# Odd layer's value and gate projections: weight layout, the token-major product helper, and where the mLSTM gates are computed

A Trainium2 kernel in Tile, reviewed for correctness before it was run.

## The reference

~~~python
import jax, jax.numpy as jnp
from jax import lax
import numpy as np
D_MODEL = 2048
BATCH = 1
SEQ = 256
DEPTH = 2
HEAD_DIM = 64
MIX_WIDTH = D_MODEL
A_WIDTH = MIX_WIDTH // 2
A_HEADS = A_WIDTH // HEAD_DIM
A_KV_HEADS = A_HEADS // 4
WINDOW = 128
B_WIDTH = MIX_WIDTH - A_WIDTH
POOL_WINDOWS = (2, 4, 8, 16)
POOL_GROUPS = len(POOL_WINDOWS)
POOL_GW = B_WIDTH // POOL_GROUPS
C_WIDTH = MIX_WIDTH // 2
C_HEADS = 4
C_DV = C_WIDTH // C_HEADS
C_DQK = C_DV // 2
C_CONV = 4
C_CHUNK = 64
FORGET_BIAS = 3.0
D_WIDTH = MIX_WIDTH - C_WIDTH
D_HEADS = D_WIDTH // HEAD_DIM
D_KV_HEADS = D_HEADS // 4
MOBA_BLOCK = 256
MOBA_TOPK = 3
MOBA_QCHUNK = 32
D_FF = 5632
FFN_CONV = 3
NORM_EPS = 1e-6
NEG_INF = -1e30
EVEN_IN = A_WIDTH + 2 * A_KV_HEADS * HEAD_DIM + B_WIDTH
ODD_IN = 2 * C_HEADS * C_DQK + 2 * C_WIDTH + 2 * C_HEADS + D_WIDTH + 2 * D_KV_HEADS * HEAD_DIM
N_EVEN = (DEPTH + 1) // 2
N_ODD = DEPTH // 2
kernel_name = 'hybrid_swa_pool_mlstm_moba_block'
def rms_norm(x, g):
    x32 = x.astype(jnp.float32)
    y = x32 * lax.rsqrt(jnp.mean(x32 * x32, axis=-1, keepdims=True) + NORM_EPS)
    return (y * g.astype(jnp.float32)).astype(x.dtype)
def alibi_slopes(n_heads):
    return jnp.asarray([2.0 ** (-8.0 * (h + 1) / n_heads) for h in range(n_heads)], jnp.float32)
def causal_depthwise_conv(x, w, b):
    K, T = w.shape[0], x.shape[1]
    xp = jnp.pad(x, ((0, 0), (K - 1, 0), (0, 0)))
    y = b
    for j in range(K):
        y = y + xp[:, j:j + T] * w[j]
    return y
def sliding_window_attention(q, k, v, sinks, slopes):
    B, T, H, hd = q.shape
    KV = k.shape[2]
    G = H // KV
    W = WINDOW
    nb = T // W
    qb = q.reshape(B, nb, W, KV, G, hd)
    def band(t):
        tp = jnp.pad(t, ((0, 0), (W, 0), (0, 0), (0, 0))).reshape(B, nb + 1, W, KV, hd)
        return jnp.concatenate([tp[:, :-1], tp[:, 1:]], axis=2)
    kb, vb = band(k), band(v)
    s = jnp.einsum('bnqkgd,bnskd->bnkgqs', qb, kb, preferred_element_type=jnp.float32)
    dist = jnp.arange(W)[:, None] + W - jnp.arange(2 * W)[None, :]
    key_abs = jnp.arange(nb)[:, None] * W + jnp.arange(2 * W)[None, :] - W
    mask = ((dist >= 0) & (dist < W))[None] & (key_abs >= 0)[:, None, :]
    bias = -slopes.reshape(KV, G, 1, 1) * dist.astype(jnp.float32)
    logits = jnp.where(mask[None, :, None, None], s + bias[None, None], NEG_INF)
    sink = jnp.broadcast_to(sinks.astype(jnp.float32).reshape(1, 1, KV, G, 1, 1), logits.shape[:-1] + (1,))
    p = jax.nn.softmax(jnp.concatenate([logits, sink], axis=-1), axis=-1)[..., :-1]
    o = jnp.einsum('bnkgqs,bnskd->bnqkgd', p.astype(v.dtype), vb)
    return o.reshape(B, T, H * hd)
def multiscale_pool_mixer(p, w, b, scale):
    B, T, C = p.shape
    pg = p.reshape(B, T, POOL_GROUPS, POOL_GW).astype(jnp.float32)
    cs = jnp.cumsum(pg, axis=1)
    pos = jnp.arange(1, T + 1, dtype=jnp.float32)
    means = []
    for g, win in enumerate(POOL_WINDOWS):
        c_g = cs[:, :, g]
        lag = jnp.pad(c_g, ((0, 0), (win, 0), (0, 0)))[:, :T]
        means.append((c_g - lag) / jnp.minimum(pos, win)[None, :, None])
    d = (jnp.stack(means, axis=2) - pg).astype(p.dtype)
    y = jnp.einsum('btgc,gcd->btgd', d, w) + b
    return y.reshape(B, T, C) * scale
def mlstm(q, k, v, i_pre, f_pre):
    B, T, H, dqk = q.shape
    dv = v.shape[-1]
    L = C_CHUNK
    nc = T // L
    f32 = jnp.float32
    def chunks(t):
        t = t.astype(f32).reshape((B, nc, L, H) + t.shape[3:])
        return jnp.moveaxis(t, 1, 0).swapaxes(2, 3)
    qs, ks, vs = chunks(q), chunks(k) * (dqk ** -0.5), chunks(v)
    ig = chunks(i_pre)
    lf = chunks(jax.nn.log_sigmoid(f_pre.astype(f32)))
    causal = jnp.tril(jnp.ones((L, L), bool))
    def step(carry, xs):
        C_st, n_st, m = carry
        qc, kc, vc, igc, lfc = xs
        b = jnp.cumsum(lfc, axis=-1)
        logd = jnp.where(causal, b[..., :, None] - b[..., None, :] + igc[..., None, :], -jnp.inf)
        m_inter = m[..., None] + b
        m_row = jnp.maximum(m_inter, jnp.max(logd, axis=-1))
        w_inter = jnp.exp(m_inter - m_row)
        s = jnp.einsum('bhld,bhsd->bhls', qc, kc) * jnp.exp(logd - m_row[..., None])
        num = w_inter[..., None] * jnp.einsum('bhld,bhvd->bhlv', qc, C_st) + jnp.einsum('bhls,bhsv->bhlv', s, vc)
        den = w_inter * jnp.einsum('bhld,bhd->bhl', qc, n_st) + jnp.sum(s, axis=-1)
        h = num / jnp.maximum(jnp.abs(den), jnp.exp(-m_row))[..., None]
        b_last = b[..., -1]
        logw = b_last[..., None] - b + igc
        m_new = jnp.maximum(m + b_last, jnp.max(logw, axis=-1))
        w_old = jnp.exp(m + b_last - m_new)
        ws = jnp.exp(logw - m_new[..., None])
        C_new = w_old[..., None, None] * C_st + jnp.einsum('bhs,bhsv,bhsd->bhvd', ws, vc, kc)
        n_new = w_old[..., None] * n_st + jnp.einsum('bhs,bhsd->bhd', ws, kc)
        return (C_new, n_new, m_new), h
    init = (jnp.zeros((B, H, dv, dqk), f32), jnp.zeros((B, H, dqk), f32), jnp.zeros((B, H), f32))
    _, hs = lax.scan(step, init, (qs, ks, vs, ig, lf))
    return hs.transpose(1, 0, 3, 2, 4).reshape(B, T, H, dv)
def moba_attention(q, k, v, slopes):
    B, T, H, hd = q.shape
    KV = k.shape[2]
    G = H // KV
    BS = MOBA_BLOCK
    QC = MOBA_QCHUNK
    f32 = jnp.float32
    nblk = -(-T // BS)
    Tp = nblk * BS
    pad = ((0, 0), (0, Tp - T), (0, 0), (0, 0))
    q, k, v = jnp.pad(q, pad), jnp.pad(k, pad), jnp.pad(v, pad)
    kb = k.reshape(B, nblk, BS, KV, hd).transpose(0, 3, 1, 2, 4)
    vb = v.reshape(B, nblk, BS, KV, hd).transpose(0, 3, 1, 2, 4)
    k_mean = jnp.mean(kb.astype(f32), axis=3)
    qg = q.reshape(B, Tp, KV, G, hd)
    gate = jnp.einsum('btkgd,bknd->bkgtn', qg.astype(f32), k_mean)
    past = jnp.arange(nblk)[None, :] < (jnp.arange(Tp) // BS)[:, None]
    gate = jnp.where(past, gate, -jnp.inf)
    topk = min(MOBA_TOPK, nblk)
    top_val, top_idx = lax.top_k(gate, topk)
    sel_ok = jnp.isfinite(top_val)
    nqc = Tp // QC
    xs = (qg.reshape(B, nqc, QC, KV, G, hd).transpose(1, 0, 2, 3, 4, 5),
          top_idx.reshape(B, KV, G, nqc, QC, topk).transpose(3, 0, 1, 2, 4, 5),
          sel_ok.reshape(B, KV, G, nqc, QC, topk).transpose(3, 0, 1, 2, 4, 5),
          jnp.arange(nqc) * QC)
    b_ix = jnp.arange(B)[:, None, None, None, None]
    kv_ix = jnp.arange(KV)[None, :, None, None, None]
    offs = jnp.arange(BS)
    slope_sel = slopes.reshape(1, KV, G, 1, 1, 1)
    slope_own = slopes.reshape(1, KV, G, 1, 1)
    def step(args):
        qc, idx, ok, start = args
        qpos = start + jnp.arange(QC)
        kg = kb[b_ix, kv_ix, idx]
        vg = vb[b_ix, kv_ix, idx]
        s_sel = jnp.einsum('bqkgd,bkgqnsd->bkgqns', qc, kg, preferred_element_type=f32)
        pos_sel = idx[..., None] * BS + offs
        s_sel = jnp.where(ok[..., None], s_sel - slope_sel * (qpos[:, None, None] - pos_sel), NEG_INF)
        own = start // BS
        k_own = lax.dynamic_index_in_dim(kb, own, axis=2, keepdims=False)
        v_own = lax.dynamic_index_in_dim(vb, own, axis=2, keepdims=False)
        s_own = jnp.einsum('bqkgd,bksd->bkgqs', qc, k_own, preferred_element_type=f32)
        dist_own = qpos[:, None] - (own * BS + offs)[None, :]
        s_own = jnp.where(dist_own >= 0, s_own - slope_own * dist_own, NEG_INF)
        logits = jnp.concatenate([s_sel.reshape(B, KV, G, QC, topk * BS), s_own], axis=-1)
        p = jax.nn.softmax(logits, axis=-1).astype(v.dtype)
        p_sel = p[..., :topk * BS].reshape(B, KV, G, QC, topk, BS)
        p_own = p[..., topk * BS:]
        return (jnp.einsum('bkgqns,bkgqnsd->bqkgd', p_sel, vg)
                + jnp.einsum('bkgqs,bksd->bqkgd', p_own, v_own))
    out = lax.map(step, xs)
    return out.transpose(1, 0, 2, 3, 4, 5).reshape(B, Tp, H * hd)[:, :T]
def even_mixer(h, w_in, w_out, sinks, pool_w, pool_b, pool_scale, slopes):
    B, T, _ = h.shape
    kvw = A_KV_HEADS * HEAD_DIM
    q, k, v, p = jnp.split(h @ w_in, [A_WIDTH, A_WIDTH + kvw, A_WIDTH + 2 * kvw], axis=-1)
    a = sliding_window_attention(q.reshape(B, T, A_HEADS, HEAD_DIM) * (HEAD_DIM ** -0.5),
                                 k.reshape(B, T, A_KV_HEADS, HEAD_DIM),
                                 v.reshape(B, T, A_KV_HEADS, HEAD_DIM), sinks, slopes)
    bo = multiscale_pool_mixer(p, pool_w, pool_b, pool_scale)
    return jnp.concatenate([a, bo], axis=-1) @ w_out
def odd_mixer(h, w_in, w_out, conv_w, conv_b, gate_b, mh_norm, slopes):
    B, T, _ = h.shape
    kvw = D_KV_HEADS * HEAD_DIM
    sizes = [2 * C_HEADS * C_DQK, C_WIDTH, C_WIDTH, 2 * C_HEADS, D_WIDTH, kvw, kvw]
    qk_c, v_c, o_c, g_c, q_d, k_d, v_d = jnp.split(h @ w_in, np.cumsum(sizes)[:-1].tolist(), axis=-1)
    qk_c = jax.nn.silu(causal_depthwise_conv(qk_c, conv_w, conv_b))
    q_c, k_c = jnp.split(qk_c, 2, axis=-1)
    g_c = g_c + gate_b
    hc = mlstm(q_c.reshape(B, T, C_HEADS, C_DQK), k_c.reshape(B, T, C_HEADS, C_DQK),
               v_c.reshape(B, T, C_HEADS, C_DV), g_c[..., :C_HEADS], g_c[..., C_HEADS:])
    hc = rms_norm(hc, mh_norm.reshape(C_HEADS, C_DV)).astype(h.dtype).reshape(B, T, C_WIDTH)
    hc = hc * jax.nn.sigmoid(o_c)
    hd_out = moba_attention(q_d.reshape(B, T, D_HEADS, HEAD_DIM) * (HEAD_DIM ** -0.5),
                            k_d.reshape(B, T, D_KV_HEADS, HEAD_DIM),
                            v_d.reshape(B, T, D_KV_HEADS, HEAD_DIM), slopes)
    return jnp.concatenate([hc, hd_out], axis=-1) @ w_out
def conv_ffn(h, w_up, conv_w, conv_b, w_down):
    u, g = jnp.split(h @ w_up, 2, axis=-1)
    g = causal_depthwise_conv(g, conv_w, conv_b)
    return (jax.nn.gelu(g, approximate=True) * u) @ w_down
def setup_inputs(seed: int = 0) -> dict:
    key = jax.random.key(seed)
    ks = jax.random.split(key, 25)
    D = D_MODEL
    def nrm(k, shape, s):
        return s * jax.random.normal(k, shape, jnp.float32)
    def gain(k, shape):
        return 1.0 + nrm(k, shape, 0.05)
    return {
        'x': nrm(ks[0], (BATCH, SEQ, D), 1.0),
        'c': nrm(ks[1], (BATCH, D), 1.0),
        'ada_w': nrm(ks[2], (DEPTH, D, 6 * D), D ** -0.5),
        'ada_b': nrm(ks[3], (DEPTH, 6 * D), 0.02),
        'norm_mix_pre': gain(ks[4], (DEPTH, D)),
        'norm_mix_post': gain(ks[5], (DEPTH, D)),
        'norm_ffn_pre': gain(ks[6], (DEPTH, D)),
        'norm_ffn_post': gain(ks[7], (DEPTH, D)),
        'ffn_w_up': nrm(ks[8], (DEPTH, D, 2 * D_FF), D ** -0.5),
        'ffn_conv_w': nrm(ks[9], (DEPTH, FFN_CONV, D_FF), FFN_CONV ** -0.5),
        'ffn_conv_b': nrm(ks[10], (DEPTH, D_FF), 0.02),
        'ffn_w_down': nrm(ks[11], (DEPTH, D_FF, D), D_FF ** -0.5),
        'ev_w_in': nrm(ks[12], (N_EVEN, D, EVEN_IN), D ** -0.5),
        'ev_w_out': nrm(ks[13], (N_EVEN, MIX_WIDTH, D), MIX_WIDTH ** -0.5),
        'ev_sinks': nrm(ks[14], (N_EVEN, A_HEADS), 1.0),
        'ev_pool_w': nrm(ks[15], (N_EVEN, POOL_GROUPS, POOL_GW, POOL_GW), POOL_GW ** -0.5),
        'ev_pool_b': nrm(ks[16], (N_EVEN, POOL_GROUPS, POOL_GW), 0.02),
        'ev_pool_scale': gain(ks[17], (N_EVEN, B_WIDTH)),
        'od_w_in': nrm(ks[18], (N_ODD, D, ODD_IN), D ** -0.5),
        'od_w_out': nrm(ks[19], (N_ODD, MIX_WIDTH, D), MIX_WIDTH ** -0.5),
        'od_conv_w': nrm(ks[20], (N_ODD, C_CONV, 2 * C_HEADS * C_DQK), C_CONV ** -0.5),
        'od_conv_b': nrm(ks[21], (N_ODD, 2 * C_HEADS * C_DQK), 0.02),
        'od_gate_b': jnp.concatenate([nrm(ks[22], (N_ODD, C_HEADS), 0.1),
                                      FORGET_BIAS + nrm(ks[23], (N_ODD, C_HEADS), 0.1)], axis=-1),
        'od_mh_norm': gain(ks[24], (N_ODD, C_WIDTH)),
    }
def reference(x, c, ada_w, ada_b, norm_mix_pre, norm_mix_post, norm_ffn_pre, norm_ffn_post,
              ffn_w_up, ffn_conv_w, ffn_conv_b, ffn_w_down,
              ev_w_in, ev_w_out, ev_sinks, ev_pool_w, ev_pool_b, ev_pool_scale,
              od_w_in, od_w_out, od_conv_w, od_conv_b, od_gate_b, od_mh_norm):
    slopes_a = alibi_slopes(A_HEADS)
    slopes_d = alibi_slopes(D_HEADS)
    c_act = jax.nn.silu(c)
    for layer in range(DEPTH):
        mod = c_act @ ada_w[layer] + ada_b[layer]
        sh_m, sc_m, gt_m, sh_f, sc_f, gt_f = [m[:, None, :] for m in jnp.split(mod, 6, axis=-1)]
        h = rms_norm(x, norm_mix_pre[layer]) * (1.0 + sc_m) + sh_m
        j = layer // 2
        if layer % 2 == 0:
            y = even_mixer(h, ev_w_in[j], ev_w_out[j], ev_sinks[j], ev_pool_w[j], ev_pool_b[j],
                           ev_pool_scale[j], slopes_a)
        else:
            y = odd_mixer(h, od_w_in[j], od_w_out[j], od_conv_w[j], od_conv_b[j], od_gate_b[j],
                          od_mh_norm[j], slopes_d)
        x = x + gt_m * rms_norm(y, norm_mix_post[layer])
        h = rms_norm(x, norm_ffn_pre[layer]) * (1.0 + sc_f) + sh_f
        y = conv_ffn(h, ffn_w_up[layer], ffn_conv_w[layer], ffn_conv_b[layer], ffn_w_down[layer])
        x = x + gt_f * rms_norm(y, norm_ffn_post[layer])
    return x
_drawn_inputs = setup_inputs
def setup_inputs(seed=0):
    import zlib
    import numpy as np
    out = dict(_drawn_inputs(seed))
    spreads = {}
    factors = {'ffn_conv_b': 6.084, 'ev_pool_b': 5.836, 'od_conv_b': 8.0, 'od_mh_norm': 13.896}
    for name, (base, spread) in spreads.items():
        noise = np.random.default_rng([zlib.crc32(name.encode()), seed]).standard_normal(out[name].shape)
        drawn = base * np.exp(spread * noise) if base else spread * noise
        out[name] = __import__('jax').numpy.asarray(drawn.astype(out[name].dtype))
    for name, factor in factors.items():
        out[name] = (out[name] * factor).astype(out[name].dtype)
    return out
~~~

## The kernel before

This version passed the check below.

Parts that the change does not touch are left out, as marked.

~~~python
from contextlib import ExitStack
import numpy as np
import concourse.bass as bass
import concourse.tile as tile
from concourse import mybir
from concourse._compat import with_exitstack
F32 = mybir.dt.float32
F32R = mybir.dt.float32r
AF = mybir.ActivationFunctionType
OP = mybir.AluOpType
AX = mybir.AxisListType
PSUM = bass.MemoryType.PSUM
D = 2048
T = 256
NK = D // 128
FF = 5632
NF = FF // 128
EPS = 1e-6
FAR = -2.6e32
FF_CHUNKS = ((0, 12), (12, 12), (24, 12), (36, 8))
SLOTS = (3, 2)
EARLY = (3, 8, 13, 18, 23, 28, 33)
ATAG = "aw"
GR = 37
N_FIRST = 24, 4
ADA_0 = 48
ADA_FIRST = 1.0
ADA_MID = 0.75
ADA_LATE = 0.5
PRE = 4
SPLITS = 4
TAIL = 2
DIAG = 4
MARK = 2
MARKED = 4
QUIET = 1
PACE_0 = (2, 2, 2, 2, 1.5, 1, 1, 0.5)
POOL_PUSH = (2, 2, 2, 2)
EV_ORDER = (0, 1, 2, 3, 4), (3, 4, 2, 0, 1)
ADA_PACE = (0.65, 0.35, 0.2)
SH_M, SC_M, GT_M, SH_F, SC_F, GT_F = range(6)
M_ADA = [(0, s, b) for b in range(4, NK) for s in (SC_M, SH_M)]
DVE_ADA = ([(0, s, b) for b in range(NK) for s in (SC_F, SH_F)] + [(0, GT_F, b) for b in range(NK)]
           + [(1, s, b) for s in (SC_M, SH_M, GT_M, SC_F, SH_F, GT_F) for b in range(NK)])
STREAM = [None] * (NK - 1) + [(0, GT_M, NK - 1)] + DVE_ADA
PAIRS = [(8 * t + j, 8 * t + 4 + j) for t in range(2) for j in range(4)]
HEADS = np.array([64 * h + e for pr in PAIRS for h in pr for e in range(64)])
def cols(v):
    return v.reshape(-1, 128).T
def w_tiles(w):
    k, m = w.shape
    return w.reshape(k // 128, 128, m // 128, 128).transpose(2, 1, 0, 3)
def w_halves(w):
    k, m = w.shape
    return w.reshape(2, 8, 128, m // 256, 256).transpose(3, 0, 2, 1, 4).reshape(-1, 128, 8, 256)
def w_quarters(w):
    k, m = w.shape
    w = w.reshape(4, 4, 128, m // 512, 4, 128).transpose(0, 3, 2, 4, 1, 5)
    return w.reshape(4, m // 512, 128, 16, 128)
def w_moving(w):
    k, m = w.shape
    return w.reshape(k // 512, 4, 128, m // 512, 512).transpose(3, 0, 2, 1, 4)
def ada_quarter(w):
    return w.reshape(4, 4, 128, 4, 4, 32).transpose(0, 2, 1, 4, 3, 5).reshape(4, 128, 4, 512)
class Smalls:
    def __init__(self):
        self.at, self.n = {}, 0
    def add(self, name, n):
        self.at[name] = (self.n, n)
        self.n += n
SM = Smalls()
for l in range(2):
    SM.add(f"ada_b{l}", 96)
    for nm in ("norm_mix_pre", "norm_mix_post", "norm_ffn_pre", "norm_ffn_post"):
        SM.add(f"{nm}{l}", NK)
    SM.add(f"ffn_w{l}", 3 * NF)
    SM.add(f"ffn_b{l}", NF)
# ... lines 78 to 84 left out
def lay_out(i):
    f = lambda n: np.asarray(i[n])
    a = {}
    a["x"] = f("x")[0]
# ... lines 89 to 91 left out
    aw = f("ada_w")
    sec = lambda l, s: aw[l][:, s * D:(s + 1) * D]
    a["ada_pe"] = np.stack([ada_quarter(sec(0, s)[:, :512]) for s in (SC_M, SH_M)])
    a["ada_g"] = sec(0, GT_M).reshape(D, NK, 4, 32).transpose(0, 2, 1, 3).reshape(NK, 128, D)
    for name, which in (("ada_dve", DVE_ADA), ("ada_m", M_ADA)):
        a[name] = np.stack([sec(l, s)[:, 128 * b:128 * b + 128].T for l, s, b in which])
    ev = f("ev_w_in")[0]
    w = w_quarters(np.concatenate([ev[:, 1024:1280], ev[:, :1024][:, HEADS], ev[:, 1536:], ev[:, 1280:1536]], axis=1))
    v = w[:, 4, :, 8:].reshape(4, 128, 2, 4, 128).swapaxes(2, 3).reshape(4, 128, 8, 128)
    a["ev_first"] = np.concatenate([w, np.concatenate([w[:, 4, :, :8], v], axis=2)[:, None]], axis=1)[:, [0, 1, 2, 3, 5]]
    wo = f("ev_w_out")[0]
    a["ev_out"] = w_moving(np.concatenate([wo[1024:], wo[:1024][HEADS]]))
    a["pool_w"] = f("ev_pool_w")[0].reshape(4, 2, 128, 256).transpose(2, 0, 1, 3)
    od = f("od_w_in")[0]
    a["od_qk"] = w_tiles(od[:, :1024])
    a["od_v"] = w_halves(od[:, 1024:2048])
    a["od_o"] = w_tiles(od[:, 2048:3072])
    g = od[:, 3072:3080]
    z = np.zeros((D, 28), g.dtype)
    a["od_g"] = np.concatenate([g[:, :4], z, g[:, 4:]], axis=1).reshape(NK, 128, 36).transpose(1, 0, 2)
    q = od[:, 3080:4104][:, HEADS]
    a["od_first"] = w_quarters(np.concatenate([od[:, 4104:4360], q[:, :256]], axis=1))
    a["od_q"] = w_tiles(q[:, 256:])
    a["od_vd"] = w_halves(od[:, 4360:4616])
    wo = f("od_w_out")[0]
    a["od_out"] = w_moving(np.concatenate([wo[1024:][HEADS], wo[:1024]]))
    up, dn = f("ffn_w_up"), f("ffn_w_down")
    for l, n in enumerate(N_FIRST):
        pairs = up[l].reshape(D, 2, NF, 128)[:, ::-1, :n // 2].transpose(0, 2, 1, 3).reshape(D, 128 * n)
        a[f"up_first{l}"] = w_quarters(pairs)
    a["up"] = np.stack([w_tiles(up[l]) for l in range(2)])
    a["down"] = np.stack([w_moving(dn[l]) for l in range(2)])
    sm = np.zeros((128, SM.n), np.float32)
    def put(name, v):
        o, n = SM.at[name]
        sm[:, o:o + n] = v
    for l in range(2):
        put(f"ada_b{l}", cols(f("ada_b")[l]))
        for nm in ("norm_mix_pre", "norm_mix_post", "norm_ffn_pre", "norm_ffn_post"):
            put(f"{nm}{l}", cols(f(nm)[l]))
        put(f"ffn_w{l}", np.concatenate([cols(f("ffn_conv_w")[l][j]) for j in range(3)], axis=1))
        put(f"ffn_b{l}", cols(f("ffn_conv_b")[l]))
    put("pool_b", cols(f("ev_pool_b")[0].reshape(-1)))
    put("pool_scale", cols(f("ev_pool_scale")[0]))
    put("sinks", np.broadcast_to(f("ev_sinks")[0], (128, 16)))
    put("od_w", np.concatenate([cols(f("od_conv_w")[0][j]) for j in range(4)], axis=1))
    put("od_b", cols(f("od_conv_b")[0]))
    put("mh", cols(f("od_mh_norm")[0]))
    gb = np.zeros((128, 2), np.float32)
    gb[0:4, 0] = f("od_gate_b")[0][:4]
    gb[0:4, 1] = f("od_gate_b")[0][4:]
    put("gate_b", gb)
    a["smalls"] = sm
    return {k: np.ascontiguousarray(v) for k, v in a.items()}
@with_exitstack
def trunk(ctx: ExitStack, tc: tile.TileContext, A, out):
    nc = tc.nc
    const = ctx.enter_context(tc.tile_pool(name="const", bufs=1))
    wst = ctx.enter_context(tc.tile_pool(name="wst", bufs=4))
    whp = ctx.enter_context(tc.tile_pool(name="whp", bufs=6))
    wlp = ctx.enter_context(tc.tile_pool(name="wlp", bufs=5))
    gr = ctx.enter_context(tc.tile_pool(name="gr", bufs=GR))
    sml = ctx.enter_context(tc.tile_pool(name="sml", bufs=4))
    pp = ctx.enter_context(tc.tile_pool(name="pp", bufs=8, space=PSUM))
    ALL = slice(None)
    def granule(dt=F32, shape=(128, 2, T)):
        return gr.tile(list(shape), dt, name="g", tag="g")
    def half(name, dt=F32):
        return sml.tile([128, T], dt, name=name, tag="t", bufs=4)
    def bank(shape):
        return pp.tile(list(shape), F32, name="ps", tag="ps")
    smalls = const.tile([128, SM.n], F32, name="smalls")
    c_col = const.tile([128, NK], F32, name="c_col")
    c_rep = const.tile([128, NK, 32], F32, name="c_rep")
    c_row = const.tile([128, D], F32, name="c_row")
    X = [const.tile([128, D], F32, name=f"x{t}") for t in range(2)]
    nc.sync.dma_start(c_col, A["c_col"])
    nc.scalar.activation(c_col, c_col, AF.Silu)
    c_parts = [granule(shape=(1, 512)) for _ in range(4)]
    nc.vector.tensor_copy(c_rep, c_col[:, :, None].to_broadcast([128, NK, 32]))
    def x_part(t, c):
        return X[t][:, 512 * c:512 * c + 512]
# ... lines 174 to 176 left out
    ones = const.tile([128, 128], F32, name="ones")
    nc.vector.memset(ones, 1.0)
    ones_r = const.tile([128, 128], F32R, name="ones_r")
    nc.vector.tensor_copy(ones_r, ones)
    ident = const.tile([128, 128], F32, name="ident")
    nc.gpsimd.affine_select(ident, ones, pattern=[[-1, 128]], compare_op=OP.is_equal, fill=0.0,
                            base=0, channel_multiplier=1)
    q_scale = const.tile([128, 8], F32, name="q_scale")
    for t, pr in enumerate(PAIRS):
        for e, h in enumerate(pr):
            nc.gpsimd.memset(q_scale[64 * e:64 * e + 64, t:t + 1], 0.125 * 2.0 ** ((h + 1) / 2))
    eps = const.tile([128, 1], F32, name="eps")
    nc.vector.memset(eps, EPS)
    dist = const.tile([128, 384], F32, name="dist")
    def distances(windowed):
        for q0, cs in ((0, slice(0, 128)), (128, slice(128, 384))):
            n = cs.stop - cs.start
            d = dist[:, cs]
            nc.gpsimd.iota(d, pattern=[[1, n]], base=-q0, channel_multiplier=-1, allow_small_or_imprecise_dtypes=True)
            nc.gpsimd.affine_select(d, d, pattern=[[-1, n]], compare_op=OP.is_ge, fill=FAR,
                                    base=q0, channel_multiplier=1)
            if windowed and q0:
                nc.gpsimd.affine_select(d, d, pattern=[[1, n]], compare_op=OP.is_gt, fill=FAR,
                                        base=128 - q0, channel_multiplier=-1)
        return dist
    after = const.tile([128, T], F32, name="after")
    nc.gpsimd.memset(after, 0.0)
    nc.gpsimd.affine_select(after, after, pattern=[[1, T]], compare_op=OP.is_ge, fill=-1e32,
                            base=0, channel_multiplier=-1)
    class Behind:
# ... lines 207 to 224 left out
        def need(self, l, s, b):
# ... lines 226 to 228 left out
            while self.count < n:
                self.push()
        def fill(self, f):
            self.fillers.append(f)
            return f
# ... lines 234 to 240 left out
    def load(src, shape=(128, NK, 128), tag="w"):
        w = wst.tile(list(shape), F32, name="w", tag=tag, bufs=SLOTS[tag == "a"])
        nc.sync.dma_start(w, src)
        return w
    def split(src, hi, lo):
        nc.scalar.activation(hi, src, AF.Copy)
        nc.vector.tensor_tensor(lo, src, hi.bitcast(F32), op=OP.subtract)
    def load_split(src, shape=(128, NK, 128), later=False):
# ... lines 249 to 251 left out
        def half(i, low_later=False):
            a, b = (n // 2) * i, n if i else n // 2
            hi = whp.tile([128, b - a, shape[2]], F32R, name="whi", tag="whi")
            lo = wlp.tile([128, b - a, shape[2]], F32R, name="wlo", tag="wlo")
# ... lines 256 to 278 left out
        return at
    def mm3(ps, lhs, rhs, first, last, **kw):
        (lh, ll), (rh, rl) = lhs, rhs
        nc.tensor.matmul(ps, lh, rh, start=first, stop=False, **kw)
# ... lines 283 to 289 left out
    class Halves:
        def __init__(self, n=128):
            self.ps = bank((128, 2, T))[0:n]
        def add(self, w, act):
            for k in range(NK):
                nc.tensor.matmul(self.ps.rearrange("p a b -> p (a b)"), w(k)[0], act(k).both, start=k == 0, stop=False,
# ... lines 296 to 299 left out
        def total(self, to=None):
            low = sml.tile([128, T], F32, name="low", tag="p", bufs=6)[0:self.ps.shape[0]] if to is None else to
# ... lines 302 to 304 left out
        def scaled(self, to, scale):
            nc.scalar.activation(to, self.ps[:, 1, :], AF.Copy, scale=scale)
            nc.vector.scalar_tensor_tensor(to, self.ps[:, 0, :], scale, to, op0=OP.mult, op1=OP.add)
            return to
    def product(src, act):
        w = load_split(src)
        p = Halves()
        p.add(w, act)
        return p
    def first_products(name, norm, pre, between):
# ... lines 315 to 319 left out
        PS = [acc[m // 2][:, m % 2, :] for m in range(4 * groups)]
        for q in range(4):
            W = list(pre) if q == 0 else []
            W += [load_split(A[name][q, g]) for g in range(len(W), groups)]
            for g in range(groups):
                for i in range(16):
# ... lines 326 to 328 left out
                    mm3(PS[4 * g + m], W[g](4 * m + k), norm.tile(4 * q + k),
                        q + k == 0 and m % 2 == 0, q == 3 and k == 3, skip_group_check=True)
                    if i % 4 == 3:
                        between(q, 4 * g + i // 4)
        return PS
    def first_of_all(norm, between):
        fixed = [bank((128, 2, T)) for _ in range(4)]
        held = [granule() for _ in range(6)]
        for q in range(4):
            norm.scale(slice(4 * q, 4 * q + 4))
            for k in range(4 * q, 4 * q + 4):
                norm.tile(k)
            for n, g in enumerate(EV_ORDER[q == 3]):
                W = load_split(A["ev_first"][q, g])
                for h in range(2):
                    stay = g < 2
                    ps = fixed[2 * g + h] if stay else bank((128, 2, T))
                    for k in range(4):
                        act = norm.tile(4 * q + k)
                        for j in range(2):
                            flags = (k == 0 and j == 0 and not (stay and q), k == 3 and not (stay and q < 3))
                            if (g, h) == (4, 1):
                                mm3(ps[:, j, :], tok(act, j), W(8 + 2 * k, 2), *flags, skip_group_check=True)
                            else:
                                mm3(ps[:, j, :], W(8 * h + 4 * j + k), act, *flags, skip_group_check=True)
                        between(q, 8 * n + 4 * h + k)
                    if not stay:
                        to = held[2 * g - 4 + h]
                        if q == 0:
                            nc.scalar.activation(to, ps, AF.Copy)
                        else:
                            nc.vector.tensor_tensor(to, ps, to, op=OP.add)
        return [t[:, j, :] for t in fixed + held for j in range(2)], held[5]
    def first_halves(name, norm, pre, between):
        groups = A[name].shape[1] // 2
        n = 4 * groups
        def banks():
            acc = [bank((128, 2, T)) for _ in range(n // 2)]
            return acc, [acc[m // 2][:, m % 2, :] for m in range(n)]
        def part(PS, g, q, last, W=None):
            W = W or load_split(A[name][q, g])
            for i in range(16):
                m, k = 2 * (i // 8) + i % 2, i // 2 % 4
                mm3(PS[4 * (g % groups) + m], W(4 * m + k), norm.tile(4 * q + k),
                    q + k == 0 and m % 2 == 0, k == 3 and q == last, skip_group_check=True)
        def quarter(q):
            norm.scale(slice(4 * q, 4 * q + 4))
            for k in range(4 * q, 4 * q + 4):
                norm.tile(k)
        norm.scale(slice(0, 4))
        norm.tiles(0, 4)
        pre[0](-1)
        acc, PS = banks()
        for q in range(2):
            if q:
                quarter(q)
            for g in range(groups):
                part(PS, g, q, 1, pre[g] if q == 0 and g < len(pre) else None)
                between()
        held = []
        for a in acc:
            h = granule()
            nc.scalar.activation(h, a, AF.Copy)
            held += [h[:, 0, :], h[:, 1, :]]
        acc, PS = banks()
# ... lines 394 to 403 left out
        for g in range(groups):
            acc = [bank((128, 2, T)) for _ in range(2)]
            PS = {4 * g + m: acc[m // 2][:, m % 2, :] for m in range(4)}
            W = [load_split(A[name][q, g]) for q in (2, 3)]
            for q in (2, 3):
                for k in range(4):
                    for m in range(4):
                        mm3(PS[4 * g + m], W[q - 2](4 * m + k), norm.tile(4 * q + k),
                            q + k == 2 and m % 2 == 0, q == 3 and k == 3, skip_group_check=True)
            for m in PS:
                nc.vector.tensor_tensor(held[m], PS[m], held[m], op=OP.add)
            yield {m: held[m] for m in PS}
    def drain(g):
        for _ in g:
            pass
    def tok(a, t):
        return tuple(p[:, 128 * t:128 * t + 128] for p in a)
    def product_tok(srcs, act, dst):
        ps = [bank((128, 256)) for _ in range(2)]
        for h, src in enumerate(srcs):
            w = load_split(src, (128, 8, 256))
            for k in range(8):
                for t in range(2):
                    mm3(ps[t], tok(act(8 * h + k), t), w(k), h + k == 0, h == 1 and k == 7)
        for t in range(2):
            nc.scalar.activation(dst[:, t, :], ps[t], AF.Copy)
    def chain(*gens):
        for g in gens:
            yield from g
    mod = {(l, s): const.tile([128, NK], F32, name=f"mod{l}{s}") for l in range(2) for s in range(6)}
    ada_b = lambda l, s: sm(f"ada_b{l}", s * NK, NK)
    def ada_first():
        for i, s in enumerate((SC_M, SH_M)):
            ps = bank((128, 4, 32))
            for k4 in range(4):
                w = load(A["ada_pe"][i, k4], (128, 4, 512), ATAG[k4 % 2])
                for r in range(4):
                    k = 4 * k4 + r
                    for j in range(4):
                        nc.tensor.matmul(ps[32 * j:32 * j + 32], c_rep[:, k, :], w[:, r, 128 * j:128 * j + 128],
                                         start=k == 0, stop=k == NK - 1, tile_position=(0, 32 * j))
                if k4 < 3:
                    yield
            tr = sml.tile([128, 4, 32], F32, name="tr", tag="t", bufs=4)
# ... lines 448 to 450 left out
    def ada_gate():
        ps = bank((128, 512))
        for k in range(NK):
            w = load(A["ada_g"][k], (128, 1, D), "a")
            for j in range(4):
                nc.tensor.matmul(ps[32 * j:32 * j + 32, :], c_rep[:, k, :], w[:, 0, 512 * j:512 * j + 512],
                                 start=k == 0, stop=k == NK - 1, tile_position=(0, 32 * j))
            if k < NK - 1:
                yield
        for i in range(2):
            c = slice(8 * i, 8 * i + 8)
            tr = sml.tile([128, 8, 32], F32, name="tr", tag="t", bufs=4)
# ... lines 463 to 473 left out
    def rstd(ss):
        st = sml.tile([128, 2], F32, name="r2", tag="r2", bufs=6)
        m, r = st[:, 0:1], st[:, 1:2]
        nc.vector.tensor_reduce(m, ss, axis=AX.X, op=OP.add)
        root = nc.scalar.activation(m, m, AF.Sqrt, bias=eps, scale=1.0 / D)
        nc.vector.reciprocal(r, m)
        return r, root
    def sums():
        return sml.tile([128, 2, 4], F32, name="ss", tag="ss", bufs=4)
    def square_sum(src, acc):
        nc.scalar.activation(granule(shape=(128, 512)), src, AF.Square, accum_out=acc)
    class Norm:
        def __init__(self, l, sc, sh, gain):
            self.ss = sums()
            self.r, self.diag, self.scaled = [], [], {}
            self.s = sml.tile([128, NK], F32, name="s", tag="s", bufs=2)
# ... lines 490 to 492 left out
        def token_tile(self, t):
            r, root = rstd(self.ss[:, t, :])
            d = sml.tile([128, 128], F32, name="diag", tag="diag", bufs=2)
            last = nc.vector.tensor_scalar(d, ident, r, None, op0=OP.mult)
            self.diag.append(d)
            self.r.append(r)
            behind.marks, behind.marked, behind.splits = [root.ins, last.ins], MARKED, SPLITS
        def scale(self, c):
# ... lines 501 to 503 left out
        def quarter(self, q):
            self.scale(slice(4 * q, 4 * q + 4))
            for k in range(4 * q, 4 * q + 4):
                self.tile(k)
        def tile(self, k):
            if k not in self.H:
                self.tiles(k, k + 1)
            return self.H[k]
        def tiles(self, k0, k1):
            PS = {k: bank((128, T)) for k in range(k0, k1)}
            for t in range(2):
                for k, ps in PS.items():
                    to = ps[:, 128 * t:128 * t + 128]
                    if k < DIAG:
                        nc.tensor.matmul(to, X[t][:, 128 * k:128 * k + 128], self.diag[t], start=True, stop=True)
                    else:
                        q, at = k // 4, 128 * (k % 4)
                        if (t, q) not in self.scaled:
                            self.scaled[t, q] = granule(shape=(128, 512))
                            nc.scalar.activation(self.scaled[t, q], x_part(t, q), AF.Copy, scale=self.r[t])
                        nc.tensor.transpose(to, self.scaled[t, q][:, at:at + 128], ident)
# ... lines 525 to 533 left out
    def preload_sqrt(src):
        d = sml.tile([128, 1], F32, name="d", tag="d", bufs=1)
        nc.scalar.activation(d, src, AF.Sqrt)
    class Post:
        def __init__(self, l, gt, gain, then, norm):
            self.l, self.gt, self.gain, self.then, self.norm = l, gt, gain, then, norm
            self.Y = {}
            self.ss = sums()
        def gates(self):
            behind.need(self.l, self.gt, NK - 1)
            a = sml.tile([128, NK], F32, name="a", tag="a", bufs=1)
            ar = sml.tile([128, 2, NK], F32R, name="ar", tag="ar", bufs=1)
# ... lines 546 to 582 left out
        def finish(self, t):
# ... lines 584 to 591 left out
            if self.norm:
                self.norm.token_tile(t)
    def product_rows(srcs, acts, post, c, first, last):
        if last and c == 3:
            behind.pace = 0
# ... lines 597 to 640 left out
    def scores(q, kz, mask, h, sink):
# ... lines 642 to 644 left out
        p = sml.tile([128, 384], F32, name="p", tag="p", bufs=6)
        st = sml.tile([128, 8], F32, name="st", tag="st", bufs=4)
# ... lines 647 to 668 left out
    def attention(Q, kz, v, mask, sinks, mix):
        P = None
        for t in range(len(PAIRS) + 1):
            while len(Q) <= min(t, len(PAIRS) - 1):
                yield
            PT = []
            if t:
                for p in P:
# ... lines 677 to 679 left out
                    PT.append(sml.tile([128, 384], F32, name="pt", tag="p", bufs=6))
                    nc.scalar.activation(PT[-1], ps, AF.Copy)
            if t < len(PAIRS):
                P = [scores(Q[t], kz[h // 4], mask, h, None if sinks is None else sinks(h)) for h in PAIRS[t]]
# ... lines 684 to 705 left out
    def new_mix():
        M = {}
# ... lines 708 to 712 left out
        return mix
    def tiles(name):
        a = A[name]
        return [a[i] for i in range(a.shape[0])]
    def project_out(name, mix, post):
        for c in range(4):
            product_rows([A[name][c, q] for q in range(4)], [mix(k) for k in range(NK)], post, c, True, True)
        return post
    def pool_consts():
        t = const.tile([128, 16], F32, name="pos")
        nc.gpsimd.iota(t, pattern=[[1, 16]], base=1, channel_multiplier=0, allow_small_or_imprecise_dtypes=True)
        r = const.tile([128, 4, 16], F32, name="rec")
        for g in range(4):
# ... lines 726 to 728 left out
    def pool_tile(g, ps, rec):
        pd = sml.tile([128, 16 + T], F32, name="pd", tag="p", bufs=6)
        nc.gpsimd.memset(pd[:, 0:16], 0.0)
        nc.scalar.activation(pd[:, 16:], ps, AF.Copy)
        s = pd
        for i in range(g + 1):
            n, lag = (2 << i) - 1, 1 << i
            z = sml.tile([128, 16 + T], F32, name="pz", tag="p", bufs=6)
# ... lines 737 to 743 left out
    def pool_group(g, ds, pw, mix):
        for m in range(2):
            ps = bank((128, T))
            for k in range(2):
                nc.tensor.matmul(ps, pw[:, g, k, 128 * m:128 * m + 128], ds[k], start=k == 0, stop=k == 1)
            j = 2 * g + m
            y = half("py")
            nc.vector.tensor_scalar(y, ps, sm("pool_b", j), sm("pool_scale", j), op0=OP.add, op1=OP.mult)
            split(y, *mix(j))
    def even_layer():
# ... lines 754 to 762 left out
        for i in range(4):
            ps = bank((128, 512))
            nc.tensor.matmul(ps, ones[0:1, :], c_parts[i], start=True, stop=True)
            nc.scalar.activation(c_row[:, 512 * i:512 * i + 512], ps, AF.Silu)
        norm = Norm(0, SC_M, SH_M, "norm_mix_pre0")
# ... lines 768 to 772 left out
        def between(q, g):
            if q < 3 and g in EARLY:
                next(quarters[q + 1])
            if q < 3 and g == 39:
                drain(quarters[q + 1])
        PS, v = first_of_all(norm, between)
        kz = key_halves(PS[0:2])
        Q = Copies()
        Q = [Q.copy(ps, scale=q_scale[:, t:t + 1]) for t, ps in enumerate(PS[2:8])]
        for t, ps in enumerate(PS[8:10]):
            nc.scalar.activation(ps, ps, AF.Copy, scale=q_scale[:, 6 + t:7 + t])
            Q.append(ps)
        rec = pool_consts()
        pw = load(A["pool_w"], (128, 4, 2, 256))
        mix = new_mix()
        behind.pace = PACE_0[0]
        att = behind.fill(attention(Q, kz, v, distances(True), lambda h: sm("sinks", h), lambda t: mix(8 + t)))
        for g in range(4):
            pool_group(g, [pool_tile(g, PS[10 + 2 * g + e], rec) for e in range(2)], pw, mix)
            next(att)
            for _ in range(POOL_PUSH[g]):
                behind.push()
        post = Post(0, GT_M, "norm_mix_post0", "up_first0", Norm(0, SC_F, SH_F, "norm_ffn_pre0"))
        for half in range(2):
            if half:
                behind.drain(att)
            for c in range(4):
                behind.pace = PACE_0[4 * half + c]
                k = 8 * half
                product_rows([A["ev_out"][c, 2 * half + q] for q in range(2)], [mix(k + i) for i in range(8)],
                             post, c, not half, bool(half))
        return post
    def gate_rows(act):
        w = load_split(A["od_g"], (128, NK, 36))
        p = Halves(36)
        p.add(w, act)
        raw = granule(shape=(128, T))
        nc.gpsimd.memset(raw, 0.0)
        p.total(raw[0:36, :])
        return raw
    def gates(raw, res):
        pf = bank((128, T))
        nc.tensor.matmul(pf[0:4, :], ident[:, 32:36], raw, start=True, stop=True)
        fi = granule()
        f, i = fi[0:4, 0, :], fi[0:4, 1, :]
        gb = sm("gate_b")
        nc.vector.tensor_scalar(f, pf[0:4, :], gb[0:4, 1:2], None, op0=OP.add)
        nc.vector.tensor_scalar(i, raw[0:4, :], gb[0:4, 0:1], None, op0=OP.add)
        ea = granule()
        e, lf = ea[0:4, 0, :], ea[0:4, 1, :]
        nc.scalar.activation(e, f, AF.Abs)
        nc.scalar.activation(e, e, AF.Exp, scale=-1.0)
        nc.scalar.activation(e, e, AF.Ln, bias=1.0)
        nc.vector.scalar_tensor_tensor(lf, f, 0.0, e, op0=OP.min, op1=OP.subtract)
        bm = granule()
        zero, b = bm[0:4, 0, :], bm[0:4, 1, :]
        nc.vector.memset(zero, 0.0)
        nc.vector.tensor_tensor_scan(b, lf, zero, 0.0, op0=OP.add, op1=OP.add)
        gm = granule()
        nc.gpsimd.memset(gm, 0.0)
        ib = granule(shape=(128, T))
        nc.gpsimd.memset(ib, 0.0)
        nc.vector.tensor_tensor(ib[0:4, :], i, b, op=OP.subtract)
        nc.vector.tensor_tensor_scan(gm[0:4, 0, :], ib[0:4, :], zero, 0.0, op0=OP.max, op1=OP.max)
        nc.vector.tensor_tensor(gm[0:4, 1, :], b, gm[0:4, 0, :], op=OP.add)
        yield
        yield
        pc = bank((128, 2, 4))
        for t in range(2):
            nc.tensor.matmul(pc[:, t, :], ib[:, 128 * t:128 * t + 128], ident[:, 0:4], start=True, stop=True)
        ibc = sml.tile([128, 2, 4], F32, name="ibc", tag="ibc", bufs=1)
        nc.vector.tensor_copy(ibc, pc)
        res += [gm, ibc]
    def mlstm(QK, V, gates, done):
        W, FL, NUM, SUM = {}, {}, {}, {}
        keep = Copies()
        while len(gates) < 2:
            yield
        gm, ibc = gates
        def weights(h):
            q, k = QK[h], QK[4 + h]
            sel = sml.tile([128, 128], F32, name="sel", tag="t", bufs=4)
            nc.vector.tensor_scalar(sel, ones, ident[:, h:h + 1], None, op0=OP.mult)
            pg = bank((128, 2, T))
            nc.tensor.matmul(pg, sel, gm, start=True, stop=True)
            w = sml.tile([128, 384], F32, name="wd", tag="p", bufs=6)
            nc.vector.scalar_tensor_tensor(w[:, 0:256], pg[:, 0, :], -1.0, after, op0=OP.mult, op1=OP.add)
# ... lines 860 to 864 left out
            nc.scalar.activation(FL[h], pg[:, 1, :], AF.Exp, scale=-1.0)
            ps = bank((128, 384))
            nc.tensor.matmul(ps[:, 0:256], k[:, 0:128], q, start=True, stop=True)
            nc.tensor.matmul(ps[:, 256:384], k[:, 128:256], q[:, 128:256], start=True, stop=True)
            nc.vector.scalar_tensor_tensor(w, ps, 128.0 ** -0.5, w, op0=OP.mult, op1=OP.mult)
            W[h] = w
        def values(h):
            w, fl = W[h], FL[h]
            pd = bank((128, T))
            nc.tensor.matmul(pd, ones, w[:, 0:256], start=True, stop=False)
            nc.tensor.matmul(pd[:, 128:256], ones, w[:, 256:384], start=False, stop=True)
            den = half("den")
            nc.scalar.activation(den, pd, AF.Abs)
            nc.vector.tensor_tensor(fl, den, fl, op=OP.max)
            nc.vector.reciprocal(fl, fl)
            NUM[h] = granule()
            SUM[h] = granule()
            for m in range(2):
                pn = bank((128, T))
                vs = lambda t: V[h][:, t, 128 * m:128 * m + 128]
                nc.tensor.matmul(pn, vs(0), w[:, 0:256], start=True, stop=False)
                nc.tensor.matmul(pn[:, 128:256], vs(1), w[:, 256:384], start=False, stop=True)
                nc.vector.tensor_tensor(NUM[h][:, m, :], pn, fl, op=OP.mult)
                nc.scalar.activation(SUM[h][:, m, :], NUM[h][:, m, :], AF.Square)
        def squares(h):
            pr = bank((128, T))
            for m in range(2):
                nc.tensor.matmul(pr, ones, SUM[h][:, m, :], start=m == 0, stop=m == 1)
            SUM[h] = keep.copy(pr)
        for i in range(6):
# ... lines 895 to 903 left out
        for h in range(4):
# ... lines 905 to 907 left out
            nc.vector.tensor_tensor(NUM[h], NUM[h], ms[:, None, :].to_broadcast([128, 2, T]), op=OP.mult)
            done.append(NUM[h])
            if h % 2:
                yield
    def odd_layer(norm, pre):
        def between(q, g):
            if q == 1:
                behind.pace = ADA_PACE[1]
        PS = first_products("od_first", norm, pre, between)
        act = norm.tile
        kz = key_halves(PS[:2])
        Q = []
        qc = Copies()
        for ps in PS[2:]:
            Q.append(qc.copy(ps, scale=q_scale[:, len(Q):len(Q) + 1]))
        v = granule()
        product_tok(tiles("od_vd"), act, v)
        mix = new_mix()
        att = behind.fill(attention(Q, kz, v, distances(False), None, mix))
        for src in tiles("od_q"):
            Q.append(product(src, act).scaled(qc.new(), q_scale[:, len(Q):len(Q) + 1]))
        G = []
        gate = behind.fill(gates(gate_rows(act), G))
        keep = Copies()
        QK = []
        for t, src in enumerate(tiles("od_qk")):
            ps = product(src, act).total()
            z = keep.new()
            cw = lambda j: sm("od_w", 8 * j + t)
            nc.scalar.activation(z, ps, AF.Identity, scale=cw(3), bias=sm("od_b", t))
            for lag in (1, 2, 3):
                nc.vector.scalar_tensor_tensor(z[:, lag:], ps[:, :T - lag], cw(3 - lag), z[:, lag:],
                                               op0=OP.mult, op1=OP.add)
            QK.append(z)
        behind.drain(gate)
        for z in QK:
            nc.scalar.activation(z, z, AF.Silu)
        src = tiles("od_v")
        C, V = [], []
        mem = behind.fill(mlstm(QK, V, G, C))
        for h in range(4):
            v = granule()
            product_tok(src[2 * h:2 * h + 2], act, v)
            V.append(v)
        behind.drain(att)
        O = Copies()
        os = []
        post = Post(1, GT_M, "norm_mix_post1", "up_first1", Norm(1, SC_F, SH_F, "norm_ffn_pre1"))
        def finish(t):
            c, o = C[t // 2][:, t % 2, :], os[t]
            nc.vector.scalar_tensor_tensor(c, c, sm("mh", t), o, op0=OP.mult, op1=OP.mult)
            split(c, *mix(8 + t))
        n = 0
        for t, src in enumerate(tiles("od_o")):
            os.append(O.new())
            nc.scalar.activation(os[t], product(src, act).total(os[t]), AF.Sigmoid)
            while n < t and n // 2 < len(C):
                finish(n)
                n += 1
# ... lines 967 to 971 left out
    def ffn(l, norm, pre):
        act = norm.tile
        then = (None, None) if l else ("od_first", Norm(1, SC_M, SH_M, "norm_mix_pre1"))
        post = Post(l, GT_F, f"norm_ffn_post{l}", *then)
# ... lines 976 to 978 left out
        def gated(f, pg, pu):
            if isinstance(pg, Halves):
                pg = pg.total()
            z = half("z")
            nc.scalar.activation(z, pg, AF.Identity, scale=cw(2, f), bias=sm(f"ffn_b{l}", f))
# ... lines 984 to 986 left out
            nc.scalar.activation(z, z, AF.Gelu_apprx_tanh)
            if isinstance(pu, Halves):
                pu = pu.total()
            nc.vector.tensor_tensor(z, pu, z, op=OP.mult)
            g = granule(F32R)
            split(z, g[:, 0, :], g[:, 1, :])
            return g[:, 0, :], g[:, 1, :]
        for ci, (f0, n) in enumerate(FF_CHUNKS):
            hid, PS = {}, []
            if ci == 0:
# ... lines 997 to 1012 left out
                else:
                    PS = first_products("up_first1", norm, pre, quarter_way)
            for f in range(f0, f0 + n):
# ... lines 1016 to 1019 left out
                else:
                    pg = product(up[NF + f], act)
                    pu = product(up[f], act)
                hid[f] = gated(f, pg, pu)
            hid = [hid[f] for f in range(f0, f0 + n)]
# ... lines 1025 to 1034 left out
def kernel(**inputs):
# ... lines 1036 to 1039 left out
    for name, a in lay_out(inputs).items():
        arrays[f"in_{name}_dram"] = a
        aps[name] = nc.dram_tensor(f"in_{name}_dram", a.shape, mybir.dt.from_np(a.dtype), kind="ExternalInput").ap()
    out = nc.dram_tensor("out_0_dram", (T, D), F32, kind="ExternalOutput").ap()
# ... lines 1044 to 1048 left out
~~~

## The change

The change folds the eight mLSTM gate columns into the MoBA value projection, so gates no longer need a weight load and product of their own. A 264-column token-major product yields both, and the small gate block is turned to gate-major rows by a matmul against the identity. The mLSTM values are projected two heads at a time with 512-column moving weights, which halves the number of stationary activation loads. `product_tok` now takes a list of weight parts with their k ranges and returns its two PSUM banks for the caller to evacuate.

~~~diff
--- before.py
+++ after.py
@@ -35,8 +35,9 @@
 MARKED = 4
 QUIET = 1
 PACE_0 = (2, 2, 2, 2, 1.5, 1, 1, 0.5)
 POOL_PUSH = (2, 2, 2, 2)
+VD_PARTS = (0, 6), (6, 12), (12, 16)
 EV_ORDER = (0, 1, 2, 3, 4), (3, 4, 2, 0, 1)
 ADA_PACE = (0.65, 0.35, 0.2)
 SH_M, SC_M, GT_M, SH_F, SC_F, GT_F = range(6)
 M_ADA = [(0, s, b) for b in range(4, NK) for s in (SC_M, SH_M)]
@@ -49,11 +50,8 @@
     return v.reshape(-1, 128).T
 def w_tiles(w):
     k, m = w.shape
     return w.reshape(k // 128, 128, m // 128, 128).transpose(2, 1, 0, 3)
-def w_halves(w):
-    k, m = w.shape
-    return w.reshape(2, 8, 128, m // 256, 256).transpose(3, 0, 2, 1, 4).reshape(-1, 128, 8, 256)
 def w_quarters(w):
     k, m = w.shape
     w = w.reshape(4, 4, 128, m // 512, 4, 128).transpose(0, 3, 2, 4, 1, 5)
     return w.reshape(4, m // 512, 128, 16, 128)
@@ -103,17 +101,16 @@
     a["ev_out"] = w_moving(np.concatenate([wo[1024:], wo[:1024][HEADS]]))
     a["pool_w"] = f("ev_pool_w")[0].reshape(4, 2, 128, 256).transpose(2, 0, 1, 3)
     od = f("od_w_in")[0]
     a["od_qk"] = w_tiles(od[:, :1024])
-    a["od_v"] = w_halves(od[:, 1024:2048])
+    a["od_v"] = w_moving(od[:, 1024:2048])
     a["od_o"] = w_tiles(od[:, 2048:3072])
-    g = od[:, 3072:3080]
-    z = np.zeros((D, 28), g.dtype)
-    a["od_g"] = np.concatenate([g[:, :4], z, g[:, 4:]], axis=1).reshape(NK, 128, 36).transpose(1, 0, 2)
     q = od[:, 3080:4104][:, HEADS]
     a["od_first"] = w_quarters(np.concatenate([od[:, 4104:4360], q[:, :256]], axis=1))
     a["od_q"] = w_tiles(q[:, 256:])
-    a["od_vd"] = w_halves(od[:, 4360:4616])
+    w = np.concatenate([od[:, 4360:4616], od[:, 3072:3080]], axis=1).reshape(NK, 128, 264).transpose(1, 0, 2)
+    for k0, k1 in VD_PARTS:
+        a[f"od_vd{k0}"] = w[:, k0:k1]
     wo = f("od_w_out")[0]
     a["od_out"] = w_moving(np.concatenate([wo[1024:][HEADS], wo[:1024]]))
     up, dn = f("ffn_w_up"), f("ffn_w_down")
     for l, n in enumerate(N_FIRST):
@@ -417,17 +414,16 @@
         for _ in g:
             pass
     def tok(a, t):
         return tuple(p[:, 128 * t:128 * t + 128] for p in a)
-    def product_tok(srcs, act, dst):
-        ps = [bank((128, 256)) for _ in range(2)]
-        for h, src in enumerate(srcs):
-            w = load_split(src, (128, 8, 256))
-            for k in range(8):
+    def product_tok(srcs, act, n):
+        ps = [bank((128, n)) for _ in range(2)]
+        for src, k0, k1 in srcs:
+            w = load_split(src, (128, k1 - k0, n))
+            for k in range(k0, k1):
                 for t in range(2):
-                    mm3(ps[t], tok(act(8 * h + k), t), w(k), h + k == 0, h == 1 and k == 7)
-        for t in range(2):
-            nc.scalar.activation(dst[:, t, :], ps[t], AF.Copy)
+                    mm3(ps[t], tok(act(k), t), w(k - k0), k == 0, k == NK - 1)
+        return ps
     def chain(*gens):
         for g in gens:
             yield from g
     mod = {(l, s): const.tile([128, NK], F32, name=f"mod{l}{s}") for l in range(2) for s in range(6)}
@@ -801,15 +797,15 @@
                 k = 8 * half
                 product_rows([A["ev_out"][c, 2 * half + q] for q in range(2)], [mix(k + i) for i in range(8)],
                              post, c, not half, bool(half))
         return post
-    def gate_rows(act):
-        w = load_split(A["od_g"], (128, NK, 36))
-        p = Halves(36)
-        p.add(w, act)
+    def gate_rows(gt):
+        ps = bank((128, T))
+        for t in range(2):
+            nc.tensor.matmul(ps[0:36, 128 * t:128 * t + 128], gt[:, t, :], ident, start=True, stop=True)
         raw = granule(shape=(128, T))
         nc.gpsimd.memset(raw, 0.0)
-        p.total(raw[0:36, :])
+        nc.scalar.activation(raw[0:36, :], ps[0:36, :], AF.Copy)
         return raw
     def gates(raw, res):
         pf = bank((128, T))
         nc.tensor.matmul(pf[0:4, :], ident[:, 32:36], raw, start=True, stop=True)
@@ -920,15 +916,20 @@
         qc = Copies()
         for ps in PS[2:]:
             Q.append(qc.copy(ps, scale=q_scale[:, len(Q):len(Q) + 1]))
         v = granule()
-        product_tok(tiles("od_vd"), act, v)
+        gt = sml.tile([128, 2, 36], F32, name="gt", tag="gt", bufs=1)
+        nc.gpsimd.memset(gt, 0.0)
+        for t, ps in enumerate(product_tok([(A[f"od_vd{k0}"], k0, k1) for k0, k1 in VD_PARTS], act, 264)):
+            nc.scalar.activation(v[:, t, :], ps[:, 0:256], AF.Copy)
+            nc.scalar.activation(gt[:, t, 0:4], ps[:, 256:260], AF.Copy)
+            nc.scalar.activation(gt[:, t, 32:36], ps[:, 260:264], AF.Copy)
         mix = new_mix()
         att = behind.fill(attention(Q, kz, v, distances(False), None, mix))
         for src in tiles("od_q"):
             Q.append(product(src, act).scaled(qc.new(), q_scale[:, len(Q):len(Q) + 1]))
         G = []
-        gate = behind.fill(gates(gate_rows(act), G))
+        gate = behind.fill(gates(gate_rows(gt), G))
         keep = Copies()
         QK = []
         for t, src in enumerate(tiles("od_qk")):
             ps = product(src, act).total()
@@ -941,15 +942,17 @@
             QK.append(z)
         behind.drain(gate)
         for z in QK:
             nc.scalar.activation(z, z, AF.Silu)
-        src = tiles("od_v")
         C, V = [], []
         mem = behind.fill(mlstm(QK, V, G, C))
-        for h in range(4):
-            v = granule()
-            product_tok(src[2 * h:2 * h + 2], act, v)
-            V.append(v)
+        for h in range(2):
+            ps = product_tok([(A["od_v"][h, q], 4 * q, 4 * q + 4) for q in range(4)], act, 512)
+            both = [granule() for _ in range(2)]
+            for t in range(2):
+                for e in range(2):
+                    nc.scalar.activation(both[e][:, t, :], ps[t][:, 256 * e:256 * e + 256], AF.Copy)
+            V += both
         behind.drain(att)
         O = Copies()
         os = []
         post = Post(1, GT_M, "norm_mix_post1", "up_first1", Norm(1, SC_F, SH_F, "norm_ffn_pre1"))
~~~

## The check

The check is the build for the chip, then a run in the instruction-level simulator with its race detector on. The run must end, and the outputs must be finite and agree with the reference within bounds. The ways it can end:

A. it passes
B. a data race: two accesses to the same memory (SBUF, PSUM or DRAM) that nothing orders, a PSUM bank conflict among them
C. a semaphore race: a wait that different increments can meet, or an increment or clear that is not ordered with a wait and can change what the wait sees
D. deadlock or hang: instructions wait on each other for ever, whether the build finds the cycle, the simulator stops, or the run times out
E. NaN or inf turns up in an output or on the way
F. wrong values: finite, but they differ from the reference by more than the check allows
G. a read of memory that was never written or still holds another tile's data, or an access out of bounds
H. the build refuses the kernel: no space, an operand or instruction that the hardware rules do not allow, or a check of the builder such as low-precision accumulation
I. the chip stops the program with an error

## The review, before the run

**Layouts.** `od[:, 4360:4616]` is v_d and `od[:, 3072:3080]` is the gates, as in the reference split. `reshape(NK, 128, 264).transpose(1, 0, 2)` puts row 128k+p at [p, k]. The three slices cover k = 0..15 once, and `ascontiguousarray` runs over everything at the end. `w_moving(od[:, 1024:2048])` gives [2, 4, 128, 4, 512], so `A["od_v"][h, q]` holds k = 4q..4q+3 for heads 2h and 2h+1. The copy from `256 * e` into `both[e]` and `V += both` keep head order 0..3. Safe.

**Accumulation.** `k` is now absolute: start falls only on k = 0 and stop only on k = 15. Each `ps[t]` has its own bank: 264 fp32 is 1056 bytes, and 512 fp32 is exactly 2 KiB. Two banks are held, as before. Four loads pass under the od_v pair instead of two, but the number held does not grow.

**Weight slots.** A staging slot holds 2048 floats and a hi/lo slot 1024. A six-row part needs 6·264 = 1584 and 3·264 = 792; the four-row part needs 1056 and 528; od_v needs 2048 and 1024. No pool grows. Three rows per half is new, but `a, b = (n // 2) * i, n if i else n // 2` handles it. The rest of `load_split` is not shown, and a finer cut there assuming an even row count would leave a row unwritten.

**Gate transpose.** `gt` is zeroed in full, then columns 0:4 and 32:36 are written for both t, so the 36-column stationary operand has no unwritten byte. The output is [36, 128] per t at disjoint columns. The second `start=True` clears only written-bits and not data (the Trainium skill, "PSUM — Partial Sum Buffer"). `Norm.tiles` and `mlstm` already read banks built this way. Rows 0:4 are i and 32:36 are f, as `ident[:, 32:36]` and `raw[0:4]` in `gates` expect. `raw` is memset before its 36 rows are overwritten. Tile orders the GpSimd, ScalarE and PE accesses.

**Numerics.** `mm3` is the hi/lo scheme already used for V. Multiplying by an fp32 identity adds sums of zeros and one value. No precision is lost that the old gate path kept.

**Fillers.** Loads were 2 + 6 + 1 + 8 + 8 = 25 and are now 3 + 6 + 8 + 8 = 25, so the pace after this section is unchanged. `att` gets one load fewer before the V phase, and `behind.drain(att)` still finishes it. `mlstm` sees V[0] after four loads instead of two. All four V entries exist before the `od_o` loop.

**Granules (37).** Activations hold about 16, finished attention outputs 8, QK 4, V 4 and `gm` 1, which is 33. The mLSTM pipeline frees QK and V while adding NUM and SUM, and stays near 34 in this estimate. V[0] and V[2] are now written later, which relieves the middle. The delayed mLSTM overlaps the first O tiles by about one step more, and by then QK is mostly free. The yields inside `attention` and part of `mlstm` are hidden, so a deadlock over slots is unlikely but not excluded.

**SBUF space.** `gt` is a new 288-byte slot. Visible allocations come to roughly 34.1 KiB of constants, 40 of staging, 24 + 20 of splits, 74 of granules and about 15 of small tiles: near 207 KiB. The Trainium skill, "SBUF — State Buffer", gives about 208 KiB usable. Roughly 1 KiB remains before hidden small tiles, so 288 bytes should fit.

**Stale names.** `od_g`, the old `od_vd` and `w_halves` have no remaining visible user, and `src` is rebound by the `od_o` loop.

Least trusted: SBUF headroom for `gt`, together with granule slots while attention and mLSTM overlap.

A 0.79, B 0.01, C 0.01, D 0.07, E 0.01, F 0.03, G 0.02, H 0.06, I 0.00

Forecast: A.

## The result

The version passed the check. It also gave the right result on a Trainium2 chip.

## Why

No run with a part left out is shown, so each slip below is reasoned from the code and marked as not run.

**Accumulation over parts.** `product_tok` now gets its weights in three or four parts, but `k` counts over the whole contraction. `mm3(ps[t], tok(act(k), t), w(k - k0), k == 0, k == NK - 1)` opens the group once and closes it once. Only the weight index is local to the part.

A start flag on `k - k0 == 0` would have opened a new group at k = 6 and k = 12. Unless a group check refused that, the bank would have kept only the last four k tiles: finite, wrong values (not run). The ranges in `VD_PARTS` meet at 6 and 12 and end at 16. The same tuples cut the array in `lay_out` and pass `k0, k1` to the product, so the two sides cannot drift apart.

**Bank size and count.** `bank((128, n))` holds 264 floats (1056 bytes) for the joint projection and 512 floats (2048 bytes) for od_v. The second fills a 2 KiB bank exactly. Two banks are held during the product, as before, and Tile orders the copies that follow after the last matmul into each bank.

**Heads.** One od_v pass gives two heads in columns 0–255 and 256–511. `both[e][:, t, :]` takes `256 * e`, and `V += both` appends heads 2h and 2h+1 in order. A wrong column offset for `e` or a wrong append would have given the right numbers to the wrong head (not run); the order of the `t` and `e` loops does not matter to the values.

**Gate transpose.** `nc.gpsimd.memset(gt, 0.0)` covers all 36 columns for both token tiles before columns 0:4 and 32:36 are written. Without it, columns 4–31 would be unwritten bytes, NaN in the simulator. Even if such a read were let through, rows 4–31 of `raw` would carry NaN, and `gates` contracts over all 128 rows with `ident[:, 32:36]`, where zero times NaN is still NaN (not run). The memset of `raw` does the same service for rows 36–127.

The two transposing matmuls write disjoint columns of one bank, each with `start=True, stop=True`. The second clears only written-bits. No later matmul accumulates onto the first half, so its data stands.

The gap at 32 keeps the forget rows where the old padded weight put them. `gates` is unchanged and finds i in `raw[0:4]` and f through `ident[:, 32:36]`.

**Order of the gate work.** `gate_rows(gt)` is an argument, so it is issued at once, after the six `od_q` products. `gt` has its own tag with one buffer and one use, so nothing competes for its slot.

**Weight slots.** The staged parts are at most 2048 floats and the split halves at most 1024, the sizes those tags already held. Three rows per half come out right, because both ends use `n // 2`.

**Filler pace.** The section keeps 25 weight loads (3 + 6 + 8 + 8 against 2 + 6 + 1 + 8 + 8). `mlstm` now gets V in pairs, after four loads and after eight. The build and run ended, so the granule slots sufficed.

**Not settled.** The margin in SBUF and the peak number of granules are not shown; the pass says only that they fit. Whether the version is faster is not shown either.

## On a chip

The Trainium skill, "PSUM — Partial Sum Buffer", says that, within one runtime process, written-bits and data persist from earlier kernels on a core. The changed groups each open with a start flag, by the code (`k == 0` and `start=True`), and this version also gave the right result on a Trainium2 chip. How it behaves over many runs or beside other kernels rests on nothing shown.

## The review in hindsight

The forecast was right. The deciding steps were the trace of "`k` is now absolute: start falls only on k = 0 and stop only on k = 15" and the check that "`gt` is zeroed in full" before a 36-column operand reads it. Those two places could most easily have given wrong or non-finite values, and each was closed by a line of code.

The slot-size check on the weight pools was also sound: it compared the new part sizes with what each tag already held.

The weaker steps were the totals. "Near 207 KiB" and "near 34 in this estimate" leave out or guess at parts that are not printed, so they bound nothing firmly. The review said so and put most of the remaining chance on D and H. It could have noted that the granule order is unchanged in one respect: the four V granules are still first written in head order, only in pairs. The visible addition to SBUF is 288 bytes a partition, before any padding.

## What to carry to other kernels

When a contraction is re-cut into parts of new sizes, check that start and stop flags use the global index, that only the weight index is local, and that one tuple drives both the host layout and the kernel's ranges. When a narrow result is padded for a transposing matmul, check that every padding column and row is written, since a zero in the other operand does not cancel a NaN. When work moves between loads that pace background generators, recount the loads and the time at which each generator's inputs appear.
